# A change to a kernel

A Trainium2 kernel in Tile. Each change is traced through the code before it is run; then its result is given, and at the end why.

## The inputs

From the reference program:

~~~python
D_MODEL = 1024
BATCH = 1
SEQ = 256
DEPTH = 2
GRID_W = 64
CTX_LEN = 256
NORM_EPS = 1e-6
N_BRANCH = 3
D_BRANCH = D_MODEL
D_RNN = D_BRANCH
LRU_BLOCKS = 8
LRU_BLOCK_W = D_RNN // LRU_BLOCKS
LRU_C = 8.0
RNN_CONV = 4
D_HYENA = D_BRANCH
HYENA_ORDER = 2
HYENA_SHORT = 3
HYENA_BANDS = 16
HYENA_EMB = 2 * HYENA_BANDS + 1
HYENA_FFN = 64
HYENA_MIN_DECAY = 3.07
HYENA_MAX_DECAY = 15.35
D_SSM = D_BRANCH
SSM_HEAD_DIM = 64
SSM_HEADS = D_SSM // SSM_HEAD_DIM
SSM_GROUPS = 2
SSM_STATE = 128
SSM_CONV = 4
SSM_CHUNK = 128
D_XBC = D_SSM + 2 * SSM_GROUPS * SSM_STATE
D_FF = -(-8 * D_MODEL // (3 * 256)) * 256
IN_SIZES = (D_RNN, D_RNN, (HYENA_ORDER + 1) * D_HYENA, D_SSM, D_XBC + 2 * SSM_HEADS, N_BRANCH * D_MODEL)
D_IN = sum(IN_SIZES)
kernel_name = 'hybrid_rglru_hyena_ssd_prefix_block'
~~~

The reference program's inputs, by name, type and shape:

~~~text
x: float32 [1, 256, 1024]
c: float32 [1, 1024]
ctx: float32 [1, 256, 1024]
c_ctx: float32 [1024]
w_mod: float32 [2, 1024, 6144]
b_mod: float32 [2, 6144]
norm_mix: float32 [2, 1024]
norm_ffn: float32 [2, 1024]
w_in: float32 [2, 1024, 10784]
rnn_conv_w: float32 [2, 4, 1024]
rnn_conv_b: float32 [2, 1024]
rnn_gate_a_w: float32 [2, 2, 8, 128, 128]
rnn_gate_a_b: float32 [2, 2, 1024]
rnn_gate_x_w: float32 [2, 2, 8, 128, 128]
rnn_gate_x_b: float32 [2, 2, 1024]
rnn_lambda: float32 [2, 2, 1024]
hy_short_w: float32 [2, 3, 3072]
hy_short_b: float32 [2, 3072]
hy_w1: float32 [2, 33, 64]
hy_b1: float32 [2, 64]
hy_w2: float32 [2, 64, 64]
hy_b2: float32 [2, 64]
hy_w3: float32 [2, 64, 4096]
hy_freq: float32 [2, 64]
hy_decay: float32 [2, 4096]
hy_bias: float32 [2, 2, 1024]
ssm_conv_w: float32 [2, 4, 1536]
ssm_conv_b: float32 [2, 1536]
ssm_a_log: float32 [2, 2, 16]
ssm_dt_bias: float32 [2, 2, 16]
ssm_d: float32 [2, 16]
ssm_norm: float32 [2, 1024]
w_branch: float32 [2, 3, 1024, 1024]
w_out: float32 [2, 1024, 1024]
w_up: float32 [2, 1024, 5632]
w_down: float32 [2, 2816, 1024]
final_norm: float32 [1024]
~~~

## The kernel

This version passes the check below. Parts that the changes do not touch are left out, as marked.

~~~python
import math
from contextlib import ExitStack
import numpy as np
import concourse.bass as bass
import concourse.tile as tile
from concourse import mybir
F32 = mybir.dt.float32
F32R = mybir.dt.float32r
AF = mybir.ActivationFunctionType
ALU = mybir.AluOpType
PSUM = bass.MemoryType.PSUM
DRAM = bass.MemoryType.DRAM
P = 128
DEPTH = 2
D = 1024
KT = D // P
NTOK = 256
T = 2 * NTOK
GW = 64
GR = NTOK // GW
EPS = 1e-6
NFF = 22
FF_PARTS = ((0, 8), (8, 8), (16, 6))
LRU_C = 8.0
NEG = -1.0e30
MT_RX, MT_RG, MT_Z, MT_P1, MT_P2, MT_SZ, MT_X, MT_B, MT_C, MT_GT, MT_DT = 0, 8, 16, 24, 32, 40, 48, 56, 58, 60, 84
NMT = 85
COLS = (
    ("norm_mix", KT), ("norm_ffn", KT), ("b_mod", 6 * KT),
    ("rnn_conv_w", 4 * KT), ("rnn_conv_b", KT), ("rnn_gate_a_b", 2 * KT), ("rnn_gate_x_b", 2 * KT),
    ("rnn_lambda", 2 * KT), ("hy_short_w", 3 * 3 * KT), ("hy_short_b", 3 * KT), ("hy_bias", 2 * KT),
# ... lines 32 to 34 left out
COL_OFF = {}
_o = 0
for _n, _w in COLS:
    COL_OFF[_n] = (_o, _w)
    _o += _w
NCOL = _o
class Block:
    def __init__(self, tc, a, out, es):
        self.tc = tc
        self.nc = tc.nc
        self.a = a
        self.out = out
        self.es = es
        self.last_act = None
    def pool(self, name, bufs=1, space=None):
        if space is None:
            return self.es.enter_context(self.tc.tile_pool(name=name, bufs=bufs))
        return self.es.enter_context(self.tc.tile_pool(name=name, bufs=bufs, space=space))
    @staticmethod
    def t(pool, shape, tag, dt=F32, bufs=None):
        return pool.tile(list(shape), dt, tag=tag, name=tag, bufs=bufs)
    def mm(self, out, lhsT, rhs, start=True, stop=True):
        self.nc.tensor.matmul(out=out, lhsT=lhsT, rhs=rhs, start=start, stop=stop)
    def act(self, out, in_, func=AF.Identity, bias=None, scale=None):
        kw = {}
        if bias is not None:
            kw["bias"] = bias
        if scale is not None:
            kw["scale"] = scale
        return self.nc.scalar.activation(out=out, in_=in_, func=func, **kw)
    def act_seq(self, out, in_, func, bias=None, scale=None):
        ins = self.act(out, in_, func, bias, scale).ins
        if self.last_act is not None:
            self.tc.add_manual_dep(ins, self.last_act,
                                   mybir.DependencyInfo(mybir.DependencyClass.NoSync, mybir.DependencyReason.DATA),
                                   reason="activation table order")
        self.last_act = ins.name
    def tt(self, out, in0, in1, op, eng=None):
        (eng or self.nc.vector).tensor_tensor(out=out, in0=in0, in1=in1, op=op)
    def stt(self, out, in0, scalar, in1, op0, op1):
        self.nc.vector.scalar_tensor_tensor(out=out, in0=in0, scalar=scalar, in1=in1, op0=op0, op1=op1)
    def ts(self, out, in0, s1, op0, s2=None, op1=None, eng=None):
        e = eng or self.nc.vector
        if op1 is None:
            e.tensor_scalar(out=out, in0=in0, scalar1=s1, scalar2=None, op0=op0)
        else:
            e.tensor_scalar(out=out, in0=in0, scalar1=s1, scalar2=s2, op0=op0, op1=op1)
    def col(self, name, i=0, n=1, rows=P):
        o, w = COL_OFF[name]
        return self.pp[:rows, o + i:o + i + n]
    def setup(self):
        nc, a, t = self.nc, self.a, self.t
        self.cp = self.pool("cp")
        self.wp = self.pool("wp")
        self.base = self.pool("base")
        self.ps_mm = self.pool("ps_mm", 3, PSUM)
        self.ps_a = self.pool("ps_a", 2, PSUM)
        self.ps_b = self.pool("ps_b", 1, PSUM)
        self.ps_c = self.pool("ps_c", 2, PSUM)
        self.dram = self.pool("dram", 1, DRAM)
        cp = self.cp
        ident = t(cp, [P, P], "ident")
        nc.sync.dma_start(out=ident, in_=a["ident"])
        ones = t(cp, [P, P], "ones")
        nc.vector.memset(ones, 1.0)
        epsc = t(cp, [P, 1], "epsc")
        nc.vector.memset(epsc, EPS)
        self.ident, self.ones, self.epsc = ident, ones, epsc
        cs = t(cp, [P, 2 * KT], "cs")
        nc.sync.dma_start(out=cs, in_=a["cc"])
        silc = t(cp, [P, KT, 32], "silc")
        nc.vector.memset(silc, 0.0)
        self.act(silc[:, :, 0:2].rearrange("p k s -> p s k"), cs.rearrange("p (s k) -> p s k", s=2), AF.Silu)
        self.silc = silc
    def setup_late(self):
        identr = self.t(self.cp, [P, P], "identr", F32R)
        self.nc.vector.tensor_copy(identr, self.ident)
        self.identr = identr
        misc = self.t(self.cp, [P, 4], "misc")
        self.nc.sync.dma_start(out=misc, in_=self.a["misc"])
        self.tneg = misc[:, 0:2]
        self.maska = misc[:, 2:3]
    def ssd_consts(self):
        nc, a, t, pl = self.nc, self.a, self.t, self.ssd_pool
        reset = t(pl, [64, T], "reset")
        nc.sync.dma_start(out=reset, in_=a["reset"])
        self.reset = reset
        mst = t(self.wp, [P, 2 * P + 32], "wst", bufs=3)
        nc.sync.dma_start(out=mst, in_=a["masksel"])
        maskr = t(pl, [P, 2, P], "maskr", F32R)
        sel = t(pl, [P, 32], "sel", F32R)
        nc.vector.tensor_copy(maskr.rearrange("p a b -> p (a b)"), mst[:, 0:2 * P])
        nc.vector.tensor_copy(sel, mst[:, 2 * P:2 * P + 32])
        self.maskr, self.sel = maskr, sel
    def hy_consts(self):
        nc, a, t, pl = self.nc, self.a, self.t, self.hy_pool
        inv = t(pl, [P, 4, P], "inv")
        nc.sync.dma_start(out=inv, in_=a["inv"])
        kbas = t(pl, [P, 5, P], "kbas")
        nc.sync.dma_start(out=kbas, in_=a["kbas"])
        emb = t(pl, [33, NTOK], "dc")
        nc.sync.dma_start(out=emb, in_=a["emb"])
        self.inv, self.kbas, self.emb = inv, kbas, emb
        fst = t(self.wp, [P, 4, P], "wst", bufs=3)
        nc.sync.dma_start(out=fst, in_=a["fwd"])
        fhi = t(pl, [P, 4, P], "fhi", F32R)
        flo = t(pl, [P, 4, P], "flo", F32R)
        self.act(fhi, fst)
        self.tt(flo, fst, fhi.bitcast(F32), ALU.subtract)
        self.fhi, self.flo = fhi, flo
    def wload(self, src, kt=KT):
        nc = self.nc
        with self.tc.high_priority(offset=200):
            st = self.t(self.wp, [P, KT, P], "wst", bufs=3)
            hi = self.t(self.wp, [P, KT, P], "whi", F32R, bufs=3)
            lo = self.t(self.wp, [P, KT, P], "wlo", F32R, bufs=3)
            nc.sync.dma_start(out=st[:, 0:kt], in_=src)
            self.act(hi[:, 0:kt], st[:, 0:kt])
            self.tt(lo[:, 0:kt], st[:, 0:kt], hi[:, 0:kt].bitcast(F32), ALU.subtract)
        return hi, lo
    def proj(self, out, w, rhi, rlo, kt=KT):
        hi, lo = w
        for k in range(kt):
            self.mm(out, hi[:, k], rhi(k), start=(k == 0), stop=False)
            self.mm(out, hi[:, k], rlo(k), start=False, stop=False)
        for k in range(kt):
            self.mm(out, lo[:, k], rhi(k), start=False, stop=(k == kt - 1))
    def inproj(self, out, mt, lo=0, hi=T, perm=False):
# ... lines 163 to 166 left out
        for s, e in spans:
            def pick(buf, s=s, e=e):
                def f(k):
                    v = buf[:, k, s:e]
                    if perm and s >= NTOK:
                        v = v.rearrange("p (r w) -> p w r", r=GR)
                    return v
                return f
            o = out[:, s - lo:e - lo]
            if perm and s >= NTOK:
                o = o.rearrange("p (w r) -> p w r", r=GR)
            self.proj(o, w, pick(self.hhi), pick(self.hlo))
    def load_cols(self):
        pp = self.t(self.cp, [P, NCOL], "pp", bufs=2)
        self.nc.sync.dma_start(out=pp, in_=self.a["cols"][self.l])
        self.pp = pp
        modt = self.t(self.cp, [P, 6, KT, 2], "modt", bufs=2)
        self.modt = modt
    def mod_part(self, q):
        ps = self.t(self.ps_c, [P, T], "c")
        for k in range(KT):
            st = self.t(self.wp, [P, KT * P], "wst", bufs=3)
            self.nc.sync.dma_start(out=st, in_=self.a["w_mod"][self.l, q, k])
            for j in range(4):
                self.mm(ps[32 * j:32 * j + 32, 0:256], self.silc[:, k], st[:, 256 * j:256 * j + 256],
                        start=(k == 0), stop=(k == KT - 1))
        row = self.t(self.base, [P, 256], "modrow")
        self.act(row, ps[:, 0:256])
        pt = self.t(self.ps_c, [P, T], "c")
        for h in range(2):
            self.nc.tensor.transpose(pt[:, h * P:h * P + P], row[:, h * P:h * P + P], self.ident)
        bm = self.col("b_mod", q * KT, KT)
        for h in range(2):
            src = pt[:, h * P:h * P + P].rearrange("p (j s) -> p j s", j=4)[:, :, 0:2]
            dst = self.modt[:, q].rearrange("p (j h) s -> p h j s", h=2)[:, h]
            b = bm.rearrange("p (j h) -> p h j", h=2)[:, h].unsqueeze(2).to_broadcast([P, 4, 2])
            self.tt(dst, src, b, ALU.add)
    def rms_r(self, sq_sum, n, f=1.0):
        ps = self.t(self.ps_c, [P, T], "c")
        self.mm(ps[:, 0:n], self.ones, sq_sum[:, 0:n])
        r = self.t(self.base, [P, T], "nr")
        self.act(r[:, 0:n], ps[:, 0:n], AF.Sqrt, bias=self.epsc, scale=f / D)
        for s in range(0, n, NTOK):
            self.nc.vector.reciprocal(out=r[:, s:s + NTOK], in_=r[:, s:s + NTOK])
        return r
    def sumsq(self, xs, n):
        acc = self.t(self.base, [P, T], "nacc")
        for k in range(KT):
            if k == 0:
                self.act(acc[:, 0:n], xs(k), AF.Square)
            else:
                sq = self.t(self.base, [P, T], "btmp", bufs=3)
                self.act(sq[:, 0:n], xs(k), AF.Square)
                self.tt(acc[:, 0:n], acc[:, 0:n], sq[:, 0:n], ALU.add)
        return acc
    def mod_norm(self, xs, streams, qsh, wname, hi, lo):
        n = NTOK * len(streams)
        acc = self.sumsq(xs, n)
        r = self.rms_r(acc, n)
        am = self.t(self.base, [P, KT, 2], "am")
        w = self.col(wname, 0, KT).unsqueeze(2).to_broadcast([P, KT, 2])
        self.stt(am, self.modt[:, qsh + 1], 1.0, w, ALU.add, ALU.mult)
        for k in range(KT):
            x = xs(k)
            tmp = self.t(self.base, [P, T], "btmp", bufs=3)
            for o, s in streams:
                sl = slice(o, o + NTOK)
                sh = self.modt[:, qsh, k, s:s + 1]
                self.stt(tmp[:, sl], x[:, sl], am[:, k, s:s + 1], r[:, sl], ALU.mult, ALU.mult)
                self.act(hi[:, k, sl], tmp[:, sl], AF.Identity, bias=sh)
                self.stt(lo[:, k, sl], tmp[:, sl], sh, hi[:, k, sl].bitcast(F32), ALU.add, ALU.subtract)
    def softplus_cols(self, pool, x, n, out):
        t = self.t
# ... lines 240 to 256 left out
    def silu2(self, out, x):
        n = x.shape[-1]
        th = self.t(self.ssd_pool, [P, T], "em", bufs=2)
        self.act(th[:, 0:n], x, AF.Tanh, scale=0.5)
        self.stt(out, th[:, 0:n], 1.0, x, ALU.add, ALU.mult)
    def conv4(self, u, ps, w0, wstep, wname, bcol, nst):
        c = lambda k: self.col(wname, w0 + k * wstep)
        self.act(u, ps, AF.Identity, bias=bcol, scale=c(2))
        uv = u.rearrange("p (s n) -> p s n", n=NTOK)
        pv = ps.rearrange("p (s n) -> p s n", n=NTOK)
        for k, sh in ((1, -1), (0, -2), (3, 1)):
            if sh < 0:
                o, i = uv[:, :, -sh:], pv[:, :, 0:NTOK + sh]
            else:
                o, i = uv[:, :, 0:NTOK - sh], pv[:, :, sh:]
            self.stt(o, i, c(k), o, ALU.mult, ALU.add)
    def ssd(self):
        nc, t, l = self.nc, self.t, self.l
        last = l == DEPTH - 1
# ... lines 276 to 278 left out
        pl, rp = self.ssd_pool, self.rg_pool
        self.ssd_consts()
        ps = t(self.ps_mm, [P, T], "mm")
        self.inproj(ps, MT_DT, perm=True)
# ... lines 283 to 331 left out
        cb = t(pl, [P, 2, T], "cb")
# ... lines 333 to 377 left out
            def state(c, d):
                xw = t(pl, [P, 512], "xw", bufs=2)
                w = wst[:, c, d * 32 + g * 8:d * 32 + g * 8 + 8].unsqueeze(2).to_broadcast([P, 8, 64])
                self.tt(xw.rearrange("p (h e) -> p h e", h=8), xt[:, c].rearrange("p (h e) -> p h e", h=8), w,
                        ALU.mult, eng=nc.gpsimd)
                pst = t(self.ps_c, [P, T], "c")
                self.mm(pst, btok[:, g, c], xw)
                return pst
# ... lines 386 to 467 left out
    def ys_tiles(self, both):
        if both:
            yc = self.t(self.base, [P, KT, NTOK], "yc")
            yl = self.t(self.base, [P, KT, NTOK], "yl")
            self.ys = (yc, yl)
            return lambda j, o: (yc if o < NTOK else yl)[:, j]
        yl = self.t(self.base, [P, KT, NTOK], "yc")
        self.ys = (yl,)
        return lambda j, o: yl[:, j]
    def lru_prep(self):
        t = self.t
        sp = t(self.cp, [P, 2 * KT], "sp_lam", bufs=2)
        nl = t(self.cp, [P, 2 * KT], "sp_nl", bufs=2)
        self.ts(nl, self.col("rnn_lambda", 0, 2 * KT), -1.0, ALU.mult)
        self.softplus_cols(self.rg_pool, nl, 2 * KT, sp)
        c8 = t(self.cp, [P, 2 * KT], "c8", bufs=2)
        ch = t(self.cp, [P, 2 * KT], "ch", bufs=2)
        self.ts(c8, sp, -LRU_C, ALU.mult)
        self.ts(ch, sp, LRU_C / 2, ALU.mult)
        self.c8, self.ch = c8, ch
    def rglru(self, yout):
        nc, t, l = self.nc, self.t, self.l
        last = l == DEPTH - 1
        y0 = NTOK if last else 0
        ny = T - y0
        pl = self.rg_pool
        self.lru_prep()
        for j in range(KT):
# ... lines 496 to 514 left out
            for d in range(2):
                av = t(pl, [P, T], f"av{d}")
                self.act_seq(av, rr[d], AF.Exp, scale=self.c8[:, d * KT + j:d * KT + j + 1])
                aa.append(av)
                self.act_seq(rr[d], rr[d], AF.Tanh, scale=self.ch[:, d * KT + j:d * KT + j + 1])
            for d in range(2):
# ... lines 521 to 527 left out
                else:
                    for s in range(2):
                        sl = slice(s * NTOK, s * NTOK + NTOK)
                        ini = 0.0 if s == 0 else h[:, 0:1]
                        nc.vector.tensor_tensor_scan(out=h[:, sl][:, ::-1], data0=av[:, sl][:, ::-1],
                                                     data1=i[:, sl][:, ::-1], initial=ini, op0=ALU.mult, op1=ALU.add)
                hs.append(h)
            yield
            ps = t(self.ps_mm, [P, T], "mm")
            self.inproj(ps[:, 0:ny], MT_RG + j, lo=y0)
# ... lines 538 to 540 left out
            self.tt(gl[:, 0:ny], gl[:, 0:ny], hs[0][:, y0:T], ALU.mult)
            nc.gpsimd.dma_start(out=yout[j][:, 0:ny], in_=gl[:, 0:ny])
            yield
    def sin_rr(self, pool, x, outs, n):
        t = self.t
# ... lines 546 to 556 left out
    def filt_mlp(self, pool):
        nc, t, l = self.nc, self.t, self.l
        w1 = t(pool, [33, 64], "w1")
        nc.sync.dma_start(out=w1, in_=self.a["hy_w1"][l])
        w2 = t(pool, [64, 64], "w2")
        nc.sync.dma_start(out=w2, in_=self.a["hy_w2"][l])
        fr = self.col("hy_freq", rows=64)
        x = t(pool, [64, NTOK], "fh00")
        ps = t(self.ps_c, [P, T], "c")
        self.mm(ps[0:64, 0:NTOK], w1, self.emb)
        self.ts(x, ps[0:64, 0:NTOK], self.col("hy_b1", rows=64), ALU.add, fr, ALU.mult)
        h1 = t(pool, [64, NTOK], "fh10")
        self.sin_rr(pool, x, [h1], NTOK)
        ps = t(self.ps_c, [P, T], "c")
        self.mm(ps[0:64, 0:NTOK], w2, h1)
        x = t(pool, [64, NTOK], "fh00")
        self.ts(x, ps[0:64, 0:NTOK], self.col("hy_b2", rows=64), ALU.add, fr, ALU.mult)
        h2 = t(pool, [P, 2, NTOK], "h2")
        nc.vector.memset(h2, 0.0)
        self.sin_rr(pool, x, [h2[0:64, 0], h2[64:128, 1]], NTOK)
        self.h2 = h2
    def filt(self, jp, pl):
        nc, t, l = self.nc, self.t, self.l
        w3 = t(pl, [P, 512], "w3", bufs=1)
        nc.sync.dma_start(out=w3, in_=self.a["hy_w3"][l, jp])
        hv = {}
        acc = t(pl, [P, 512], "l1")
        cl = t(pl, [P, 8], "fcl", bufs=2)
        def to_cols(o, src):
            row = t(pl, [1, 512], "row")
            self.act(row, src)
            line = t(self.dram, [4, P], "line", bufs=4)
            nc.gpsimd.dma_start(out=line.rearrange("a p -> (a p)").unsqueeze(0), in_=row)
            nc.gpsimd.dma_start(out=cl[:, o:o + 4], in_=line.rearrange("a p -> p a"))
        for d in range(2):
            dcy = t(pl, [P, 512], "dcy")
            nc.sync.dma_start(out=dcy, in_=self.a["hy_decay"][l, jp, d * 512:d * 512 + 512].partition_broadcast(P))
            for ti in range(2):
                ps = t(self.ps_c, [P, T], "c")
                self.mm(ps, self.h2[:, d, ti * P:ti * P + P], w3)
                dc = t(pl, [P, 512], "dc")
                self.act_seq(dc, dcy, AF.Exp, scale=self.tneg[:, ti:ti + 1])
                h = t(pl, [P, 512], f"fh{ti}{d}")
                if ti == 0:
                    if d == 0:
                        to_cols(4, ps[0:1])
                    self.stt(h, ps, self.maska, dc, ALU.mult, ALU.mult)
                else:
                    self.tt(h, ps, dc, ALU.mult)
                hv[ti, d] = h
                if ti == 0 and d == 0:
                    self.act(acc, h, AF.Abs)
                else:
                    self.act(dc, h, AF.Abs)
                    self.tt(acc, acc, dc, ALU.add, eng=nc.gpsimd)
        ps = t(self.ps_c, [P, T], "c")
        self.mm(ps, self.ones, acc)
        to_cols(0, ps[0:1])
        l1, k0 = cl[:, 0:4], cl[:, 4:8]
        inv = t(pl, [P, 4], "finv", bufs=2)
        self.act(inv, k0, AF.Abs)
        self.tt(inv, inv, l1, ALU.add)
        nc.vector.reciprocal(out=inv, in_=inv)
        cb = t(pl, [P, 4], "fcb", bufs=2)
        self.tt(cb, inv, k0, ALU.mult)
        o, _ = COL_OFF["hy_bias"]
        hb = self.pp[:, o:o + 2 * KT].rearrange("p (o j) -> p o j", o=2)[:, :, 2 * jp:2 * jp + 2]
        self.tt(cb.rearrange("p (o j) -> p o j", o=2), cb.rearrange("p (o j) -> p o j", o=2), hb, ALU.add)
        a0, a1, b0, b1 = hv[0, 0], hv[0, 1], hv[1, 0], hv[1, 1]
        s0 = t(pl, [P, 512], "fs0")
        gp = nc.gpsimd
        self.tt(s0, a0, a1, ALU.add, eng=gp)
        self.tt(a0, a0, a1, ALU.subtract, eng=gp)
        self.tt(a1, b0, b1, ALU.add, eng=gp)
        self.tt(b0, b0, b1, ALU.subtract, eng=gp)
        self.tt(b1, s0, a1, ALU.add, eng=gp)
        self.tt(s0, s0, a1, ALU.subtract, eng=gp)
        self.tt(a1, a0, b0, ALU.subtract, eng=gp)
        self.tt(a0, a0, b0, ALU.add, eng=gp)
        ks = t(pl, [P, 5, 512], "ks", bufs=2)
        for n, src in enumerate((b1, s0, b1, a1, a0)):
            ps = t(self.ps_c, [P, T], "c")
            self.mm(ps, self.kbas[:, n], src)
            self.act(ks[:, n], ps)
        return ks.rearrange("p n (o c) -> p n o c", o=2), inv, cb
    def hyena(self, yout):
        nc, t, l = self.nc, self.t, self.l
        last = l == DEPTH - 1
        pl = self.hy_pool
        self.hy_consts()
        self.filt_mlp(pl)
        yield
        nxt = self.filt(0, pl)
        yield
        for jp in range(KT // 2):
            ks, inv, cb = nxt
            units = [[2 * jp], [2 * jp + 1]] if not last else [[2 * jp, 2 * jp + 1]]
            for un, js in enumerate(units):
                parts = []
                for n, m0 in enumerate((MT_Z, MT_P1, MT_P2)):
                    ps = t(self.ps_mm, [P, T], "mm")
                    u = t(pl, [P, 2, NTOK], f"hp{n}", bufs=2)
                    w = NTOK if last else T
                    for e, j in enumerate(js):
                        q = slice(e * w, e * w + w)
                        self.inproj(ps[:, q], m0 + j, lo=NTOK if last else 0)
                        ci = n * KT + j
                        uf = u.rearrange("p s n -> p (s n)")[:, q]
                        pf = ps[:, q]
                        self.act(uf, pf, AF.Identity, bias=self.col("hy_short_b", ci),
                                 scale=self.col("hy_short_w", 3 * KT + ci))
                        uv = uf.rearrange("p (s n) -> p s n", n=NTOK)
                        pv = pf.rearrange("p (s n) -> p s n", n=NTOK)
                        self.stt(uv[:, :, 1:], pv[:, :, 0:NTOK - 1], self.col("hy_short_w", ci), uv[:, :, 1:],
                                 ALU.mult, ALU.add)
                        self.stt(uv[:, :, 0:NTOK - 1], pv[:, :, 1:], self.col("hy_short_w", 6 * KT + ci),
                                 uv[:, :, 0:NTOK - 1], ALU.mult, ALU.add)
                    parts.append(u)
                    if n < 2:
                        yield
                if un == len(units) - 1 and jp + 1 < KT // 2:
                    nxt = self.filt(jp + 1, pl)
                z = parts[0]
                for o in range(2):
                    z = self.hy_order(pl, z, parts[o + 1], o, ks, inv, cb, un, js, last)
                if last:
                    for e, j in enumerate(js):
                        nc.gpsimd.dma_start(out=yout[j][:, 0:NTOK], in_=z[:, e])
                else:
                    nc.gpsimd.dma_start(out=yout[js[0]], in_=z.rearrange("p s n -> p (s n)"))
                yield
    def hy_order(self, pl, z, p, o, ks, inv, cb, un, js, last):
        nc, t = self.nc, self.t
        rev = slice(NTOK - 1, P - 1, -1)
        sd = t(pl, [P, 2, 2, P], "sd")
        self.tt(sd[:, 0], z[:, :, 0:P], z[:, :, rev], ALU.add)
        self.tt(sd[:, 1], z[:, :, 0:P], z[:, :, rev], ALU.subtract)
        pt = t(self.ps_c, [P, T], "c")
        for b in range(4):
            nc.tensor.transpose(pt[:, b * P:b * P + P], sd[:, b // 2, b % 2], self.ident)
        th = t(pl, [P, 2, 2 * P], "th", F32R)
        tl = t(pl, [P, 2, 2 * P], "tl", F32R)
        self.act(th.rearrange("p a b -> p (a b)"), pt)
        self.tt(tl.rearrange("p a b -> p (a b)"), pt, th.rearrange("p a b -> p (a b)").bitcast(F32), ALU.subtract)
        fc = t(self.ps_a, [P, 2, 256], "a")
        fs = t(self.ps_a, [P, 2, 256], "a")
        for f, grp, b, src in ((fc, 0, 0, 0), (fc, 1, 1, 1), (fs, 0, 2, 1), (fs, 1, 3, 0)):
            self.mm(f[:, grp], self.fhi[:, b], th[:, src], start=True, stop=False)
            self.mm(f[:, grp], self.fhi[:, b], tl[:, src], start=False, stop=False)
            self.mm(f[:, grp], self.flo[:, b], th[:, src], start=False, stop=True)
        def kv(sl):
            v = ks[:, sl, o]
            if last:
                return v
            return v[:, :, un * P:un * P + P].unsqueeze(2).to_broadcast([P, 2, 2, P])
        def fv(f):
            return f if last else f.rearrange("p g (s c) -> p g s c", s=2)
        kr, kq, ki = kv(slice(0, 2)), kv(slice(2, 0, -1)), kv(slice(3, 5))
        pp = t(pl, [P, 2, 256], "pp", bufs=1)
        qq = t(pl, [P, 2, 256], "qq", bufs=1)
        t1 = t(pl, [P, 2, 256], "t1")
        self.tt(fv(pp), fv(fc), kr, ALU.mult)
        self.tt(fv(t1), fv(fs), ki, ALU.mult)
        self.tt(pp, pp, t1, ALU.add)
        t2 = t(pl, [P, 2, 256], "t1")
        self.tt(fv(qq), fv(fs), kq, ALU.mult)
        self.tt(fv(t2), fv(fc), ki, ALU.mult)
        self.tt(qq, qq, t2, ALU.subtract)
        uv = t(self.ps_b, [P, 2, 2, P], "b")
        for s in range(2):
            c = slice(s * P, s * P + P)
            self.mm(uv[:, 0, s], pp[:, 0, c], self.inv[:, 0], start=True, stop=False)
            self.mm(uv[:, 0, s], qq[:, 1, c], self.inv[:, 3], start=False, stop=True)
            self.mm(uv[:, 1, s], pp[:, 1, c], self.inv[:, 1], start=True, stop=False)
            self.mm(uv[:, 1, s], qq[:, 0, c], self.inv[:, 2], start=False, stop=True)
        vs = t(pl, [P, 2, P], "vs")
        g = t(pl, [P, 2, NTOK], "t1")
        spans = [(slice(0, 2), un)] if not last else [(slice(0, 1), 0), (slice(1, 2), 1)]
        for sp, ti in spans:
            ci = o * 2 + ti
            iv, cv = inv[:, ci:ci + 1], cb[:, ci:ci + 1]
            self.act(vs[:, sp], uv[:, 1, sp], AF.Identity, scale=iv)
            self.stt(g[:, sp, 0:P], z[:, sp, 0:P], cv, vs[:, sp], ALU.mult, ALU.add)
            self.stt(g[:, sp, rev], z[:, sp, rev], cv, vs[:, sp], ALU.mult, ALU.subtract)
            self.stt(g[:, sp, 0:P], uv[:, 0, sp], iv, g[:, sp, 0:P], ALU.mult, ALU.add)
            self.stt(g[:, sp, rev], uv[:, 0, sp], iv, g[:, sp, rev], ALU.mult, ALU.add)
        self.tt(p, p, g, ALU.mult)
        return p
    def split_branch(self, b, yd, n):
        t = self.t
        shi = t(self.sp_pool, [P, KT, n], "shi", F32R)
        slo = t(self.sp_pool, [P, KT, n], "slo", F32R)
        for j in range(KT):
            if b == 2:
                for s in range(n // NTOK):
                    sl = slice(s * NTOK, s * NTOK + NTOK)
                    y = self.ys[s][:, j]
                    self.stt(y, y, self.nh[:, j:j + 1], self.ys_r[:, sl], ALU.mult, ALU.mult)
                    self.act(shi[:, j, sl], y)
                    self.tt(slo[:, j, sl], y, shi[:, j, sl].bitcast(F32), ALU.subtract)
            else:
                y = t(self.base, [P, T], "yld", bufs=2)
                self.nc.gpsimd.dma_start(out=y[:, 0:n], in_=yd[j][:, 0:n])
                self.act(shi[:, j], y[:, 0:n])
                self.tt(slo[:, j], y[:, 0:n], shi[:, j].bitcast(F32), ALU.subtract)
        return shi, slo
    def branch(self, b, yd, first):
        t, l = self.t, self.l
        last = l == DEPTH - 1
        y0 = NTOK if last else 0
        n = T - y0
        shi, slo = self.split_branch(b, yd, n)
        if first:
            m = [t(self.base, [P, KT, NTOK], "yc")]
            if not last:
                m.append(t(self.base, [P, KT, NTOK], "yl"))
            self.m = m
        for j in range(KT):
            ps = t(self.ps_mm, [P, T], "mm")
            self.inproj(ps[:, 0:n], MT_GT + b * KT + j, lo=y0)
            g = t(self.base, [P, T], "btmp", bufs=3)
            self.act(g[:, 0:n], ps[:, 0:n], AF.Sigmoid)
            pb = t(self.ps_mm, [P, T], "mm")
            w = self.wload(self.a["w_branch"][l, b, j])
            self.proj(pb[:, 0:n], w, lambda k: shi[:, k], lambda k: slo[:, k])
            if first:
                for s, m in enumerate(self.m):
                    sl = slice(s * NTOK, s * NTOK + NTOK)
                    self.tt(m[:, j], pb[:, sl], g[:, sl], ALU.mult)
            else:
                self.tt(g[:, 0:n], pb[:, 0:n], g[:, 0:n], ALU.mult)
                for s, m in enumerate(self.m):
                    sl = slice(s * NTOK, s * NTOK + NTOK)
                    self.tt(m[:, j], m[:, j], g[:, sl], ALU.add)
    def out_proj(self, xprev, xnew):
        t, l = self.t, self.l
        last = l == DEPTH - 1
        n = NTOK if last else T
        mh, ml = [], []
        for j in range(KT):
            a = t(self.v_pool, [P, T], "vh", F32R, bufs=11)
            b = t(self.v_pool, [P, T], "vl", F32R, bufs=11)
            for s, m in enumerate(self.m):
                sl = slice(s * NTOK, s * NTOK + NTOK)
                self.act(a[:, sl], m[:, j])
                self.tt(b[:, sl], m[:, j], a[:, sl].bitcast(F32), ALU.subtract)
            mh.append(a)
            ml.append(b)
        for j in range(KT):
            ps = t(self.ps_mm, [P, T], "mm")
# ... lines 807 to 809 left out
            for s in range(n // NTOK):
                sl = slice(s * NTOK, s * NTOK + NTOK)
                si = 1 if last else s
                self.stt(xnew[s][:, j], ps[:, sl], self.modt[:, 2, j, si:si + 1], xp[:, sl], ALU.mult, ALU.add)
    def ffn(self, x, hi, lo):
        t, l = self.t, self.l
        last = l == DEPTH - 1
        n = NTOK if last else T
        for k0, nk in FF_PARTS:
            vh, vl = [], []
            for f in range(k0, k0 + nk):
                pg = t(self.ps_mm, [P, T], "mm")
                w = self.wload(self.a["w_up"][l, 0, f])
                self.proj(pg[:, 0:n], w, lambda k: hi[:, k, 0:n], lambda k: lo[:, k, 0:n])
                sg = t(self.base, [P, T], "btmp", bufs=3)
                self.act(sg[:, 0:n], pg[:, 0:n], AF.Silu)
                pu = t(self.ps_mm, [P, T], "mm")
                w = self.wload(self.a["w_up"][l, 1, f])
                self.proj(pu[:, 0:n], w, lambda k: hi[:, k, 0:n], lambda k: lo[:, k, 0:n])
                self.tt(sg[:, 0:n], pu[:, 0:n], sg[:, 0:n], ALU.mult)
                a = t(self.v_pool, [P, T], "vh", F32R, bufs=11)
                b = t(self.v_pool, [P, T], "vl", F32R, bufs=11)
                self.act(a[:, 0:n], sg[:, 0:n])
                self.tt(b[:, 0:n], sg[:, 0:n], a[:, 0:n].bitcast(F32), ALU.subtract)
                vh.append(a)
                vl.append(b)
            for j in range(KT):
                ps = t(self.ps_mm, [P, T], "mm")
                w = self.wload(self.a["w_down"][l, j][:, k0:k0 + nk], nk)
                self.proj(ps[:, 0:n], w, lambda k: vh[k][:, 0:n], lambda k: vl[k][:, 0:n], nk)
                for s in range(n // NTOK):
                    sl = slice(s * NTOK, s * NTOK + NTOK)
                    si = 1 if last else s
                    self.stt(x[s][:, j], ps[:, sl], self.modt[:, 5, j, si:si + 1], x[s][:, j], ALU.mult, ALU.add)
    def run(self):
        nc, t = self.nc, self.t
        self.setup()
        x0 = [t(self.base, [P, KT, NTOK], "yc"), t(self.base, [P, KT, NTOK], "yl")]
        for s in range(2):
            nc.sync.dma_start(out=x0[s], in_=self.a["x"][s])
        yr = [t(self.dram, [P, T], f"yr{j}") for j in range(KT)]
        yh = [t(self.dram, [P, T], f"yh{j}") for j in range(KT)]
        x = x0
        for l in range(DEPTH):
            self.l = l
            last = l == DEPTH - 1
            if l == 0:
                self.load_cols()
                for q in (1, 0):
                    self.mod_part(q)
                self.setup_late()
            hhi = t(self.base, [P, KT, T], "hhi", F32R)
            hlo = t(self.base, [P, KT, T], "hlo", F32R)
            self.hhi, self.hlo = hhi, hlo
            for s in range(2):
                self.mod_norm(lambda k: x[s][:, k], [(0, s)], 0, "norm_mix",
                              hhi[:, :, s * NTOK:s * NTOK + NTOK], hlo[:, :, s * NTOK:s * NTOK + NTOK])
            with self.tc.tile_pool(name=f"rg{l}", bufs=1) as self.rg_pool:
                with self.tc.tile_pool(name=f"ssd{l}", bufs=1) as self.ssd_pool:
                    self.ssd()
                with self.tc.tile_pool(name=f"hy{l}", bufs=1) as self.hy_pool:
                    gh, gr = self.hyena(yh), self.rglru(yr)
                    done = object()
                    pat = (gr, gr, gh, gh) + (gh, gr, gh, gr, gh) * KT
                    if last:
                        pat = (gr, gr, gh, gh) + (gh, gr, gr, gh, gr, gr, gh) * KT
                    for g in pat + (gr,) * 16 + (gh,) * 16:
                        next(g, done)
            with self.tc.tile_pool(name=f"sp{l}", bufs=1) as self.sp_pool:
                with self.tc.tile_pool(name=f"v{l}", bufs=1) as self.v_pool:
                    self.branch(2, None, True)
                    for q in range(2, 6):
                        self.mod_part(q)
                    self.branch(0, yr, False)
                    self.branch(1, yh, False)
                    def xprev(j):
                        if last:
                            return x[1][:, j]
                        b = t(self.base, [P, T], "yld", bufs=2)
                        for s in range(2):
                            nc.gpsimd.dma_start(out=b[:, s * NTOK:s * NTOK + NTOK], in_=self.a["x"][s, :, j])
                        return b
                    if last:
                        xn = [x[1]]
                    else:
                        xn = [t(self.base, [P, KT, NTOK], "yc"), t(self.base, [P, KT, NTOK], "yl")]
                    self.out_proj(xprev, xn)
                    n = NTOK * len(xn)
                    h2h = t(self.sp_pool, [P, KT, n], "shi", F32R)
                    h2l = t(self.sp_pool, [P, KT, n], "slo", F32R)
                    for s in range(len(xn)):
                        sl = slice(s * NTOK, s * NTOK + NTOK)
                        self.mod_norm(lambda k: xn[s][:, k], [(0, 1 if last else s)], 3, "norm_ffn",
                                      h2h[:, :, sl], h2l[:, :, sl])
                    modt = self.modt
                    if not last:
                        self.l = l + 1
                        self.load_cols()
                        self.modt, modt = modt, self.modt
                        self.l = l
                    self.ffn(xn, h2h, h2l)
                    if not last:
                        self.l = l + 1
                        self.modt = modt
                        for q in (1, 0):
                            self.mod_part(q)
            x = xn
        acc = self.sumsq(lambda k: x[0][:, k], NTOK)
        r = self.rms_r(acc, NTOK)
        fn = t(self.cp, [P, KT], "fn")
        nc.sync.dma_start(out=fn, in_=self.a["final_norm"])
        for k in range(KT):
            o = t(self.base, [P, T], "btmp", bufs=3)
            self.stt(o[:, 0:NTOK], x[0][:, k], fn[:, k:k + 1], r[:, 0:NTOK], ALU.mult, ALU.mult)
            nc.sync.dma_start(out=self.out[k], in_=o[:, 0:NTOK])
def build(tc, a, out):
    with ExitStack() as es:
        Block(tc, a, out, es).run()
def _consts():
    i = np.arange(P)
    f = np.float64
    tt = i[:, None].astype(f) + 0.5
    ev, od = (2 * i)[None].astype(f), (2 * i + 1)[None].astype(f)
    w = 2 * np.pi / 512
    ce, co = np.cos(w * tt * ev), np.cos(w * tt * od)
# ... lines 935 to 938 left out
    we[0] = 1.0
    inv = np.stack([ce.T * we, co.T * 2, se.T * we, so.T * 2], 1) / 512
    p = i[:, None].astype(f)
    kce, kco = np.cos(w * p * ev), np.cos(w * p * od)
    kse, kso = -np.sin(w * p * ev), -np.sin(w * p * od)
# ... lines 944 to 947 left out
    kq[0, 0] = 1.0
    kbas = np.stack([kce, kco, kq, kse, kso], 1)
    f4 = np.float32
    n = NTOK
    tl = np.linspace(0.0, 1.0, n, dtype=f4)
    bands = np.linspace(1e-4, 15, 16, dtype=f4)
    ang = f4(2.0 * math.pi / n) * np.arange(n, dtype=f4)[:, None] * bands[None]
    emb = np.concatenate([tl[:, None], np.cos(ang), np.sin(ang)], -1)
    jb = 256 - i
    jb[0] = 128
# ... lines 958 to 962 left out
    misc[0, 2] = 0.0
    s, l = i[:, None], i[None]
    masksel = np.zeros((P, 2 * P + 32), f4)
    masksel[:, 0:P] = np.where(l >= s, 0.0, NEG)
# ... lines 967 to 973 left out
    reset[32:64, P - 1::P] = 0.0
    return {"ident": np.eye(P, dtype=f4), "fwd": fwd.astype(f4), "inv": inv.astype(f4), "kbas": kbas.astype(f4),
            "emb": np.ascontiguousarray(emb[tok].T), "misc": misc, "masksel": masksel, "reset": reset}
def layout(inp):
    g = {k: np.asarray(v) for k, v in inp.items()}
    def chan(v):
        v = v.reshape(-1, v.shape[-1] // P, P)
        return v.reshape(-1, P).T
    def tiles(w):
        k, m = w.shape
        return np.ascontiguousarray(w.reshape(k // P, P, m // P, P).transpose(2, 1, 0, 3))
    def row_col(v):
        c = np.zeros((P, 1), np.float32)
        c[:v.shape[0], 0] = v
        return c
# ... lines 989 to 1016 left out
    cols = []
# ... lines 1018 to 1034 left out
def kernel(**inputs):
    import concourse.bacc as _bacc
    from concourse.bass_utils import run_bass_kernel_spmd as _run
    arrays = layout(inputs)
    nc = _bacc.Bacc("TRN2", target_bir_lowering=False, num_devices=1)
    a = {k: nc.dram_tensor(f"in_{k}", v.shape, F32, kind="ExternalInput").ap() for k, v in arrays.items()}
    out = nc.dram_tensor("out", (KT, P, NTOK), F32, kind="ExternalOutput").ap()
    with tile.TileContext(nc) as tc:
        build(tc, a, out)
    r = _run(nc, [{f"in_{k}": v for k, v in arrays.items()}], core_ids=[0])
    o = r.results[0]["out"]
    return np.ascontiguousarray(o.reshape(D, NTOK).T).reshape(1, NTOK, D)
~~~

## The check

Each version is built for the chip and then run in the instruction-level simulator with its race detector on. The run must end, and the outputs must be finite and agree with the reference within bounds. A version can fail by a data race, a semaphore race, a deadlock, NaN or inf, wrong values, a read of memory that it has not written, or a refusal by the build. The simulator fills memory that was never written with NaN and refuses most reads of bytes that still belong to an earlier tile. Tile gives a tile its slot at its first write; tiles of one tag take their slots in the order in which the code first writes them, while other ready work may be reordered; a deadlock over slots is found when the kernel is built. The race detector takes semaphore waits and drains, with what follows from them, as order. Queue order serves between TensorE's matmuls and transposes, except in the row-tile case below; on another engine it does not order a compute instruction's write after an earlier compute instruction's read, whatever the distance. It also counts as data races, when nothing orders them, two engines on one PSUM bank and 32-partition quadrant, reads included; two matmuls from different row tiles of one tiling mode into one bank and quadrant; and two Pool instructions in which different Q7 cores both read or both write the same 16 partitions, the cores being counted from each operand's start partition. A wait on an engine's compute instruction covers its earlier compute instructions. Most reads of SBUF or PSUM bytes last written under another tensor's name are refused, padding included.

## Change 1, to the kernel above

~~~diff
--- before.py
+++ after.py
@@ -46,6 +46,7 @@
         self.out = out
         self.es = es
         self.last_act = None
+        self.sidework = None
     def pool(self, name, bufs=1, space=None):
         if space is None:
             return self.es.enter_context(self.tc.tile_pool(name=name, bufs=bufs))
@@ -177,30 +178,44 @@
                 o = o.rearrange("p (w r) -> p w r", r=GR)
             self.proj(o, w, pick(self.hhi), pick(self.hlo))
     def load_cols(self):
-        pp = self.t(self.cp, [P, NCOL], "pp", bufs=2)
-        self.nc.sync.dma_start(out=pp, in_=self.a["cols"][self.l])
-        self.pp = pp
-        modt = self.t(self.cp, [P, 6, KT, 2], "modt", bufs=2)
-        self.modt = modt
-    def mod_part(self, q):
+        self.pps, self.modts = [], []
+        for l in range(DEPTH):
+            pp = self.t(self.cp, [P, NCOL], f"pp{l}")
+            self.nc.sync.dma_start(out=pp, in_=self.a["cols"][l])
+            modt = self.t(self.cp, [P, 6, KT, 2], f"modt{l}")
+            self.pps.append(pp)
+            self.modts.append(modt)
+    def mod_part(self, l, q, pp, modt):
         ps = self.t(self.ps_c, [P, T], "c")
         for k in range(KT):
             st = self.t(self.wp, [P, KT * P], "wst", bufs=3)
-            self.nc.sync.dma_start(out=st, in_=self.a["w_mod"][self.l, q, k])
+            self.nc.sync.dma_start(out=st, in_=self.a["w_mod"][l, q, k])
             for j in range(4):
                 self.mm(ps[32 * j:32 * j + 32, 0:256], self.silc[:, k], st[:, 256 * j:256 * j + 256],
                         start=(k == 0), stop=(k == KT - 1))
+            yield
         row = self.t(self.base, [P, 256], "modrow")
         self.act(row, ps[:, 0:256])
         pt = self.t(self.ps_c, [P, T], "c")
         for h in range(2):
             self.nc.tensor.transpose(pt[:, h * P:h * P + P], row[:, h * P:h * P + P], self.ident)
-        bm = self.col("b_mod", q * KT, KT)
+        o, _ = COL_OFF["b_mod"]
+        bm = pp[:, o + q * KT:o + q * KT + KT]
         for h in range(2):
             src = pt[:, h * P:h * P + P].rearrange("p (j s) -> p j s", j=4)[:, :, 0:2]
-            dst = self.modt[:, q].rearrange("p (j h) s -> p h j s", h=2)[:, h]
+            dst = modt[:, q].rearrange("p (j h) s -> p h j s", h=2)[:, h]
             b = bm.rearrange("p (j h) -> p h j", h=2)[:, h].unsqueeze(2).to_broadcast([P, 4, 2])
             self.tt(dst, src, b, ALU.add)
+    def mods(self, l, qs):
+        for q in qs:
+            yield from self.mod_part(l, q, self.pps[l], self.modts[l])
+    def side(self, n=1):
+        for _ in range(n):
+            if self.sidework is not None and next(self.sidework, 0) == 0:
+                self.sidework = None
+    def side_all(self):
+        while self.sidework is not None:
+            self.side()
     def rms_r(self, sq_sum, n, f=1.0):
         ps = self.t(self.ps_c, [P, T], "c")
         self.mm(ps[:, 0:n], self.ones, sq_sum[:, 0:n])
@@ -577,8 +592,8 @@
         self.h2 = h2
     def filt(self, jp, pl):
         nc, t, l = self.nc, self.t, self.l
-        w3 = t(pl, [P, 512], "w3", bufs=1)
-        nc.sync.dma_start(out=w3, in_=self.a["hy_w3"][l, jp])
+        w3 = t(pl, [P, 512], "w3", bufs=2)
+        nc.gpsimd.dma_start(out=w3, in_=self.a["hy_w3"][l, jp])
         hv = {}
         acc = t(pl, [P, 512], "l1")
         cl = t(pl, [P, 8], "fcl", bufs=2)
@@ -589,8 +604,8 @@
             nc.gpsimd.dma_start(out=line.rearrange("a p -> (a p)").unsqueeze(0), in_=row)
             nc.gpsimd.dma_start(out=cl[:, o:o + 4], in_=line.rearrange("a p -> p a"))
         for d in range(2):
-            dcy = t(pl, [P, 512], "dcy")
-            nc.sync.dma_start(out=dcy, in_=self.a["hy_decay"][l, jp, d * 512:d * 512 + 512].partition_broadcast(P))
+            dcy = t(pl, [P, 512], "dcy", bufs=2)
+            nc.gpsimd.dma_start(out=dcy, in_=self.a["hy_decay"][l, jp, d * 512:d * 512 + 512].partition_broadcast(P))
             for ti in range(2):
                 ps = t(self.ps_c, [P, T], "c")
                 self.mm(ps, self.h2[:, d, ti * P:ti * P + P], w3)
@@ -633,12 +648,13 @@
         self.tt(s0, s0, a1, ALU.subtract, eng=gp)
         self.tt(a1, a0, b0, ALU.subtract, eng=gp)
         self.tt(a0, a0, b0, ALU.add, eng=gp)
-        ks = t(pl, [P, 5, 512], "ks", bufs=2)
+        ks = [t(pl, [P, 5, 256], "ks", bufs=3) for o in range(2)]
         for n, src in enumerate((b1, s0, b1, a1, a0)):
             ps = t(self.ps_c, [P, T], "c")
             self.mm(ps, self.kbas[:, n], src)
-            self.act(ks[:, n], ps)
-        return ks.rearrange("p n (o c) -> p n o c", o=2), inv, cb
+            for o in range(2):
+                self.act(ks[o][:, n], ps[:, o * 256:o * 256 + 256])
+        return ks, inv, cb
     def hyena(self, yout):
         nc, t, l = self.nc, self.t, self.l
         last = l == DEPTH - 1
@@ -705,7 +721,7 @@
             self.mm(f[:, grp], self.fhi[:, b], tl[:, src], start=False, stop=False)
             self.mm(f[:, grp], self.flo[:, b], th[:, src], start=False, stop=True)
         def kv(sl):
-            v = ks[:, sl, o]
+            v = ks[o][:, sl]
             if last:
                 return v
             return v[:, :, un * P:un * P + P].unsqueeze(2).to_broadcast([P, 2, 2, P])
@@ -777,6 +793,7 @@
             g = t(self.base, [P, T], "btmp", bufs=3)
             self.act(g[:, 0:n], ps[:, 0:n], AF.Sigmoid)
             pb = t(self.ps_mm, [P, T], "mm")
+            self.side()
             w = self.wload(self.a["w_branch"][l, b, j])
             self.proj(pb[:, 0:n], w, lambda k: shi[:, k], lambda k: slo[:, k])
             if first:
@@ -824,6 +841,7 @@
                 sg = t(self.base, [P, T], "btmp", bufs=3)
                 self.act(sg[:, 0:n], pg[:, 0:n], AF.Silu)
                 pu = t(self.ps_mm, [P, T], "mm")
+                self.side()
                 w = self.wload(self.a["w_up"][l, 1, f])
                 self.proj(pu[:, 0:n], w, lambda k: hi[:, k, 0:n], lambda k: lo[:, k, 0:n])
                 self.tt(sg[:, 0:n], pu[:, 0:n], sg[:, 0:n], ALU.mult)
@@ -835,6 +853,7 @@
                 vl.append(b)
             for j in range(KT):
                 ps = t(self.ps_mm, [P, T], "mm")
+                self.side()
                 w = self.wload(self.a["w_down"][l, j][:, k0:k0 + nk], nk)
                 self.proj(ps[:, 0:n], w, lambda k: vh[k][:, 0:n], lambda k: vl[k][:, 0:n], nk)
                 for s in range(n // NTOK):
@@ -855,9 +874,10 @@
             last = l == DEPTH - 1
             if l == 0:
                 self.load_cols()
-                for q in (1, 0):
-                    self.mod_part(q)
+                self.sidework = self.mods(0, (1, 0))
+                self.side_all()
                 self.setup_late()
+            self.pp, self.modt = self.pps[l], self.modts[l]
             hhi = t(self.base, [P, KT, T], "hhi", F32R)
             hlo = t(self.base, [P, KT, T], "hlo", F32R)
             self.hhi, self.hlo = hhi, hlo
@@ -877,11 +897,12 @@
                         next(g, done)
             with self.tc.tile_pool(name=f"sp{l}", bufs=1) as self.sp_pool:
                 with self.tc.tile_pool(name=f"v{l}", bufs=1) as self.v_pool:
+                    if not last:
+                        self.sidework = self.mods(l, (2, 3, 4, 5))
                     self.branch(2, None, True)
-                    for q in range(2, 6):
-                        self.mod_part(q)
                     self.branch(0, yr, False)
                     self.branch(1, yh, False)
+                    self.side_all()
                     def xprev(j):
                         if last:
                             return x[1][:, j]
@@ -901,18 +922,11 @@
                         sl = slice(s * NTOK, s * NTOK + NTOK)
                         self.mod_norm(lambda k: xn[s][:, k], [(0, 1 if last else s)], 3, "norm_ffn",
                                       h2h[:, :, sl], h2l[:, :, sl])
-                    modt = self.modt
                     if not last:
-                        self.l = l + 1
-                        self.load_cols()
-                        self.modt, modt = modt, self.modt
-                        self.l = l
+                        self.sidework = self.mods(l + 1, (1, 0, 2, 3, 4, 5))
+                        self.side(6)
                     self.ffn(xn, h2h, h2l)
-                    if not last:
-                        self.l = l + 1
-                        self.modt = modt
-                        for q in (1, 0):
-                            self.mod_part(q)
+                    self.side_all()
             x = xn
         acc = self.sumsq(lambda k: x[0][:, k], NTOK)
         r = self.rms_r(acc, NTOK)
~~~

### Trace

1. The diff, in its order.
   - `self.sidework = None`: Python state only.
   - `load_cols`: `pp0`, `pp1`, `modt0`, `modt1` replace two-slot `pp` and `modt` in `cp`.
   - `mod_part`: a generator yielding after each k; it touches `c` (PSUM), `wst`, `modrow`, `modt`. `mods`, `side`, `side_all` drive it.
   - `filt`: `w3` and `dcy` get two slots and load from the Pool queue.
   - `ks`: one `[P, 5, 512]` tile with two slots becomes two `[P, 5, 256]` tiles of one tag with `bufs=3`; each of five PSUM tiles is copied out by two ACTs.
   - `hy_order`: `v = ks[o][:, sl]`.
   - `branch`, `ffn`: `self.side()` before certain `wload` calls.
   - `run`: the side work is set and drained there; `self.pp` and `self.modt` are chosen per layer.

2. Columns and modulation tiles. Each of `pp0` and `pp1` is written by its own DMA before any reader. `mod_part` takes `bm = pp[:, o + q * KT:...]` from the tile it is given, the same columns as `col("b_mod", q * KT, KT)`. Is a `modt` slice read before it is written? Layer 0 reads q = 0, 1 after `side_all`; q = 2 in `out_proj` and q = 3, 4, 5 later, after the `side_all` following `branch(1, ...)`. Layer 1's six parts end by the `side_all` after `ffn`. `self.modt` remains `modts[0]` during that `ffn`. Each reader follows its writer in the code and Tile tracks the dependency, so this closes.

3. Trip counts of the side work. Layer 0 has four parts of 8 yields, 32 in all, against 8 + 8 + 8 = 24 calls in the branches; `side_all` supplies the rest. For layer 1 there are 48 yields, against 6 + 22 + 3·8 = 52 calls. `next(self.sidework, 0) == 0` ends only on exhaustion, since a bare yield gives `None`. The counts are sound.

4. Does a half-done `mod_part` block the `c` tag? Its `ps` stays open over eight yields. Between them `branch` takes slots of `mm`, `wst`, `whi`, `wlo`, `btmp`, `yld`, `shi`, `slo`, `yc` and `yl`; `ffn` takes slots of `mm`, weights, `btmp`, `vh` and `vl`. Neither allocates `c`; `mod_norm`, which does through `rms_r`, lies after a `side_all` and before the next `sidework`. Each `st` of 1024 fp32 matches the `wst` slot and is freed by its four matmuls. The open accumulation has its own bank, and `start` is issued once per 32-partition quadrant; the PSUM page of the Trainium skill makes the cleared region one bank by the written quadrants, so matmuls into the `mm` banks do not clear its bits. No cycle here.

5. The new queue for `w3` and `dcy`. `nc.gpsimd.dma_start` is a plain copy, with a DRAM broadcast source and an SBUF destination. Both tiles are fully written before their readers, and slot reuse is tracked by Tile. Space in the `hy` pool: `w3` adds 2 KiB, `dcy` adds 2 KiB, `ks` falls from 2·10 KiB to 3·5 KiB; the net is 1 KiB less. This part closes.

6. Indices of the new `ks`. `ps[:, o * 256:o * 256 + 256]` matches the old `(o c)` split. `ks[o][:, sl]` is `[P, 2, 256]`; in layer 0 the slice `un * P` reaches 128 columns and broadcasts to `[P, 2, 2, P]`. `slice(2, 0, -1)` picks entries 2 and 1 as before. Values and shapes are right.

7. Slots of `ks`, by hand, layer 0. `nxt = self.filt(0, pl)` writes A0 and A1 into slots 0 and 1. In `jp = 0`, unit `un = 0` reads both. At `un = 1`, the condition `un == len(units) - 1 and jp + 1 < KT // 2` holds, so `filt(1, pl)` is issued before unit 1's `hy_order` calls. It wants B0 and B1. B0 takes slot 2. B1 is the fourth tile on three slots and needs A0 to be released. A0's last reads are `self.tt(fv(pp), fv(fc), kr, ALU.mult)` and its companions in `hy_order` with `o = 0`, `un = 1`, which come after `filt(1)` in the code.
   The question is whether that `hy_order` can be scheduled ahead of the blocked copy.

8. The `c` tag in that stretch. It has two slots, from `self.ps_c = self.pool("ps_c", 2, PSUM)`. In `filt(1)`:
   - n = 0: `ps` takes one slot; `self.act(ks[0][:, 0], ...)` runs into B0; `self.act(ks[1][:, 0], ...)` is B1's first write and has no slot. This `ps` cannot be released.
   - n = 1: `ps` takes the other slot; its copy to B0 can run, but its copy to B1 needs B1 too. This `ps` is held as well.
   - n = 2, 3, 4: each `ps` needs a `c` slot and none is free.

   The following `hy_order` begins with `pt = t(self.ps_c, [P, T], "c")`, first written by `nc.tensor.transpose(pt[...], ...)`. That first write stands behind n = 2, 3 and 4 in the tag's order, and no slot is free even without that order.

9. The chain from `pt` to A0. `th` is `self.act(th..., pt)`; `fc` and `fs` are matmuls on `th` and `tl`; the products with `kr`, `ki` and `kq`, the last reads of A0, need `fc` and `fs`. Thus B1 waits for A0's release, that waits for `fc`, `fc` for `th`, `th` for `pt`, `pt` for a `c` slot, and both `c` slots wait for B1. This is a cycle.

10. Can reordering break it? The two holders of `c` can be released only by writing B1. A1 cannot free a slot instead, because it is read at `o = 1`, after the result of `o = 0`. Work from `rglru` releases neither `ks` nor those two `c` tiles. In the old kernel a whole `filt(1)` pair was one tile in the second of two slots, so all five copies could finish before `hy_order`. Layer 1 has one unit per `jp` and the same order, but layer 0 meets the cycle first.

11. Weighing. Side work, modulation tiles, queue moves and index changes all hold. The three-slot `ks` does not: with A0 and A1 live, B1 must be written before `c` can drain, and `c` must drain before A0 can end. It is met at `jp = 0`, `un = 1` of layer 0 on every schedule. The forecast is a deadlock over slots, found at build.

Verdict before the run: it deadlocks (chance of passing: 3 in 100).

### Result

The version deadlocked.

~~~text
DeadlockException: Deadlock detected!
Tile gw_4138 (needed by I-4139, InstDMACopy from kernel.py::512) is waiting for a slot of tag 'gw' (without tag= or offset=, a tile's tag is its name) of pool 'rg0' (bufs=2); all of that tag's slots are held by gw_3413, gw_3731.
Tile yld_6005 (needed by I-6006, InstDMACopy from kernel.py::775) is waiting for a slot of tag 'yld' (without tag= or offset=, a tile's tag is its name) of pool 'base' (bufs=2); all of that tag's slots are held by yld_5997, yld_6001.
Tile dcy_4636 (needed by I-4637, InstDMACopy from kernel.py::608) is waiting for a slot of tag 'dcy' (without tag= or offset=, a tile's tag is its name) of pool 'hy0' (bufs=2); all of that tag's slots are held by dcy_3911, dcy_3933.
Tile ks_3250 (needed by I-3254, InstActivation from kernel.py::65) is waiting for a slot of tag 'ks' (without tag= or offset=, a tile's tag is its name) of pool 'hy0' (bufs=3); all of that tag's slots are held by ks_2631, ks_2632, ks_3249.
Tile c_3259 (needed by I-3260, InstMatmult from kernel.py::58) is waiting for a slot of tag 'c' (without tag= or offset=, a tile's tag is its name) of pool 'ps_c' (bufs=2); all of that tag's slots are held by c_3251, c_3255.
Tile hp0_3697 (needed by I-3728, InstActivation from kernel.py::65) is waiting for a slot of tag 'hp0' (without tag= or offset=, a tile's tag is its name) of pool 'hy0' (bufs=2); all of that tag's slots are held by hp0_2972, hp0_3379.
Tile whi_4142 (needed by I-4145, InstActivation from kernel.py::65) is waiting for a slot of tag 'whi' (without tag= or offset=, a tile's tag is its name) of pool 'wp' (bufs=3); all of that tag's slots are held by whi_3839, whi_3875, whi_4106.
Tile mm_3837 (needed by I-3844, InstMatmult from kernel.py::58) is waiting for a slot of tag 'mm' (without tag= or offset=, a tile's tag is its name) of pool 'ps_mm' (bufs=3); all of that tag's slots are held by mm_3519, mm_3696, mm_3802.
[cut]
~~~

## Trying a fix

Steps 7 to 9 found this fault. `ks_3250` (B1) waits while `ks_2631`, `ks_2632` (A0, A1) and `ks_3249` (B0) hold all three slots; `c_3259` waits behind `c_3251` and `c_3255`, whose second copies need B1. Filling B1 only after the `o = 0` reads of A0 supplies the order, with three slots kept.

~~~diff
--- before.py
+++ after.py
@@ -650,10 +650,11 @@
         self.tt(a0, a0, b0, ALU.add, eng=gp)
         ks = [t(pl, [P, 5, 256], "ks", bufs=3) for o in range(2)]
-        for n, src in enumerate((b1, s0, b1, a1, a0)):
-            ps = t(self.ps_c, [P, T], "c")
-            self.mm(ps, self.kbas[:, n], src)
-            for o in range(2):
-                self.act(ks[o][:, n], ps[:, o * 256:o * 256 + 256])
-        return ks, inv, cb
+        def half(o):
+            for n, src in enumerate((b1, s0, b1, a1, a0)):
+                ps = t(self.ps_c, [P, T], "c")
+                self.mm(ps[:, 0:256], self.kbas[:, n], src[:, o * 256:o * 256 + 256])
+                self.act(ks[o][:, n], ps[:, 0:256])
+        half(0)
+        return ks, inv, cb, half
     def hyena(self, yout):
         nc, t, l = self.nc, self.t, self.l
@@ -664,7 +665,8 @@
         yield
         nxt = self.filt(0, pl)
+        nxt[3](1)
         yield
         for jp in range(KT // 2):
-            ks, inv, cb = nxt
+            ks, inv, cb, _ = nxt
             units = [[2 * jp], [2 * jp + 1]] if not last else [[2 * jp, 2 * jp + 1]]
             for un, js in enumerate(units):
@@ -696,4 +698,6 @@
                 for o in range(2):
                     z = self.hy_order(pl, z, parts[o + 1], o, ks, inv, cb, un, js, last)
+                    if o == 0 and un == len(units) - 1 and jp + 1 < KT // 2:
+                        nxt[3](1)
                 if last:
                     for e, j in enumerate(js):
~~~

B0 takes the third slot and its five `c` tiles drain alone. The `o = 0` order then gets `pt`, ends A0, and B1 takes that slot; the next pair's first half takes A1's slot after `o = 1`. Every wait now points to earlier code. The filter sources live longer, but the next `filt` comes after both halves, and no space is added. The remaining risk is a second fault in the side work or queue moves, hidden until now. Chance of passing: 87 in 100.

The patched version passed the check.

The build completes and the check passes, so the ring was the only fault the check found; the patched version was not run on a chip. The patch cures the fault and keeps three slots. It gives up loading both halves before `hy_order`, and needs ten half-width matmuls and `c` tiles per pair instead of five. `bufs=4` is another place, at 5 KiB more per partition; whether that fits is not shown.

## Why change 1 failed

The deciding rule comes from the check's statement: a tile gets its slot at its first write, and tiles of one tag are first written in code order. A PSUM tile copied into two tiles is held until both copies are made, so until both targets have a slot. If one of them waits for later work that needs PSUM from the same tag, nothing can move once such held tiles fill every slot of that tag, as the first two of five do here. Before the change, `ks` had `bufs=2` with a whole pair in each slot, so every copy had its target.

On a chip. The build stops while the instructions are being ordered, so no program exists and nothing reaches a chip.

The trace in hindsight. The forecast was right, and steps 7 to 10 decided it. Recounted, the side work is 32 yields against 24 calls in layer 0's branches and 48 against 52 for layer 1, and the `hy` pool change is 2 + 2 − 5 = −1 KiB. The failing run did not test the closings on side work, queues and indices. The patched version keeps those parts and passes, except that the `o * 256` split moves from the copy out of PSUM to the matmul's `src`; no run tested any of them alone. Step 4 says `branch` allocates no `c` tile; part of `inproj` is left out, so that rests on unseen lines.

To carry over. When a tile is split into several of one tag with fewer slots than two full sets, check whether the shared PSUM tiles that must fill a late one can take every slot of their tag before the work that frees its slot gets PSUM from that tag.
